# A change to a kernel

A Trainium2 kernel in raw Bass. Each change is traced through the code before it is run; then its result is given, and at the end why.

## The inputs

From the reference program:

~~~python
D_MODEL = 1024
BATCH = 1
SEQ = 1024
DEPTH = 1
DEC_BATCH = 8
DEC_SEQ = 4
PAST_LEN = 2048
PAGE_SIZE = 128
RW_HEADS = 8
RW_HEAD_DIM = 64
RW_WIDTH = RW_HEADS * RW_HEAD_DIM
DECAY_LORA = 64
A_LORA = 64
GATE_LORA = 128
RW_PROJ = 3 * RW_WIDTH + DECAY_LORA + A_LORA + GATE_LORA
RW_SPLITS = (RW_WIDTH, 2 * RW_WIDTH, 3 * RW_WIDTH, 3 * RW_WIDTH + DECAY_LORA, 3 * RW_WIDTH + DECAY_LORA + A_LORA)
LNX_EPS = 64e-5
MLA_HEADS = 8
QK_NOPE = 64
QK_ROPE = 32
V_DIM = 64
Q_LORA = 384
KV_LORA = 256
MLA_WIDTH = MLA_HEADS * V_DIM
MLA_PROJ = Q_LORA + KV_LORA + QK_ROPE
MLA_SCALE = (QK_NOPE + QK_ROPE) ** -0.5
ROPE_THETA = 10000.0
Q_BLOCK = 128
IN_PROJ = MLA_PROJ + RW_PROJ
MIX_WIDTH = RW_WIDTH + MLA_WIDTH
N_MEM = 256
MEM_HEADS = 4
MEM_HEAD_DIM = D_MODEL // MEM_HEADS
MEM_SCALE = MEM_HEAD_DIM ** -0.5
D_FF = 2816
CONV_W = 3
NORM_EPS = 1e-6
kernel_name = 'hymba_rwkv7_mla_memory_convffn_step'
~~~

The reference program's inputs, by name, type and shape:

~~~text
x_prompt: float32 [1, 1024, 1024]
x_sample: float32 [8, 4, 1024]
cache_mla_latent: float32 [1, 160, 128, 256]
cache_mla_krope: float32 [1, 160, 128, 32]
cache_mem_k: float32 [1, 8, 256, 4, 256]
cache_mem_v: float32 [1, 8, 256, 4, 256]
state_rwkv: float32 [1, 8, 8, 64, 64]
state_rwkv_shift: float32 [1, 8, 1792]
state_ffn_conv: float32 [1, 8, 2, 5632]
page_table: int32 [8, 16]
mem_prompt: float32 [1, 256, 1024]
g_mix: float32 [1, 1024]
w_in: float32 [1, 1024, 2464]
q_norm_g: float32 [1, 384]
kv_norm_g: float32 [1, 256]
w_uq: float32 [1, 384, 768]
w_ukv: float32 [1, 256, 1024]
g_mla_out: float32 [1, 512]
rw_mu: float32 [1, 1792]
rw_w0: float32 [1, 512]
rw_w2: float32 [1, 64, 512]
rw_a0: float32 [1, 512]
rw_a2: float32 [1, 64, 512]
rw_g2: float32 [1, 128, 512]
rw_k_k: float32 [1, 512]
rw_k_a: float32 [1, 512]
rw_r_k: float32 [1, 8, 64]
rw_lnx_g: float32 [1, 512]
rw_lnx_b: float32 [1, 512]
w_o: float32 [1, 1024, 1024]
g_mem_q: float32 [1, 1024]
g_mem_kv: float32 [1, 1024]
w_mq: float32 [1, 1024, 1024]
w_mk: float32 [1, 1024, 1024]
w_mv: float32 [1, 1024, 1024]
w_mo: float32 [1, 1024, 1024]
g_ffn: float32 [1, 1024]
w_up: float32 [1, 1024, 5632]
conv_w: float32 [1, 3, 5632]
conv_b: float32 [1, 5632]
w_down: float32 [1, 2816, 1024]
g_final: float32 [1024]
~~~

## The kernel

This version passes the check below. Parts that the changes do not touch are left out, as marked.

~~~python
from contextlib import ExitStack
import numpy as np
import concourse.bass as bass
from concourse import mybir
F32 = mybir.dt.float32
FR = mybir.dt.float32r
I32 = mybir.dt.int32
ALU = mybir.AluOpType
ACT = mybir.ActivationFunctionType
AX = mybir.AxisListType.X
P = 128
D = 1024
TP, NB, TSEQ = 1024, 8, 4
# ... lines 14 to 24 left out
CH = 64
NCH = TP // CH
# ... lines 27 to 58 left out
    same = head[:, None] == head[None, :]
# ... lines 60 to 106 left out
        self.psum = ctx.enter_context(nc.psum_tensor("psum", [P, 8 * 512], F32))
        self.bank = [self.psum[:, i * 512:(i + 1) * 512] for i in range(8)]
    def sb(self, ctx, name, shape, dt=F32):
        return ctx.enter_context(self.nc.sbuf_tensor(name, shape, dt))
    def at(self, base, name, shape, dt=F32, words=0):
        return self.nc.alloc_sbuf_tensor_at(name, shape, dt, offset=base + 4 * words)
# ... lines 113 to 137 left out
        self.k, self.S = k, {x: k.sem(f"{name}_{x}") for x in ("sums", "root", "inv")}
# ... lines 139 to 152 left out
class TokenScale:
    W = C3 // 4
    def __init__(self, k, name, ctx):
        self.k, self.S = k, {x: k.sem(f"{name}_{x}") for x in ("sums", "root", "inv", "wide", "copied")}
# ... lines 157 to 162 left out
    def widen(self, pe, n, bank):
        W = self.W
# ... lines 165 to 170 left out
    def act(self, act):
        act.wait_ge(self.S["sums"], 1)
        act.activation(self.col[0:self.W, :], self.k.bank[7][0:self.W, 0:T // self.W], ACT.Sqrt,
                       bias=self.k.mask("eps", 1, self.W), scale=1.0 / D).then_inc(self.S["root"], 1)
# ... lines 175 to 177 left out
    def dve(self, dve):
        dve.wait_ge(self.S["root"], 1)
        dve.reciprocal(self.col[0:self.W, :], self.col[0:self.W, :]).then_inc(self.S["inv"], 1)
class NextInput:
    def __init__(self, k, name, gain, H, L, sq):
        self.k, self.gain, self.H, self.L, self.sq = k, gain, H, L, sq
        self.S = {x: k.sem(f"{name}_{x}") for x in ("high", "squared", "low", "added")}
# ... lines 185 to 191 left out
    def dve(self, dve, m):
        x = self.k.x[:, bass.ds(m, 1), :]
        dve.wait_ge(self.S["high"], m + 1)
        dve.scalar_tensor_tensor(self.L[:, bass.ds(m, 1), :], x, self.k.vecs[:, bass.ds(VEC[self.gain] + m, 1)],
                                 self.H[:, bass.ds(m, 1), :].bitcast(F32), ALU.mult, ALU.subtract).then_inc(self.S["low"], 1)
# ... lines 197 to 204 left out
def linear_stage(k, name, w, ep, H, L, slot, part, rows=None, nxt=None, then=()):
# ... lines 206 to 208 left out
    with ExitStack() as ctx:
        norm = TokenScale(k, rows, ctx) if rows else None
        with nc.Block() as block:
# ... lines 212 to 257 left out
            def _(dve):
                def rest(m):
                    dve.wait_ge(w_high, m)
                    dve.tensor_tensor(part[:, m % 2, 1], slot[:, m % 2], part[:, m % 2, 0].bitcast(F32), ALU.subtract).then_inc(w_low, 1)
# ... lines 262 to 282 left out
def proj_stage(k, H, L, x, wide, wv_at, mpw_at):
# ... lines 284 to 286 left out
    S = {n: k.sem(f"pj_{n}") for n in (
        "masks", "vecs", "rot", "sh_in", "w_high", "w_low", "high", "squared", "added", "low", "x_sums", "x_root", "x_inv",
        "made", "taken", "n_sq", "n_added", "n_sums", "n_root", "n_inv", "n_done", "rope", "last", "diff", "first", "shifted", "zero")}
# ... lines 290 to 302 left out
    with ExitStack() as ctx:
# ... lines 304 to 306 left out
        with nc.Block() as block:
# ... lines 308 to 431 left out
            def _(dve):
# ... lines 433 to 436 left out
                def prepare(n, i):
                    dve.wait_ge(S["high"], DK * n + i + 1)
                    dve.wait_ge(S["squared"], DK * n + i + 1)
                    dve.scalar_tensor_tensor(third(L[:, i, :], n), third(x[:, i, :], n), k.vec("g_mix", i),
                                             third(H[:, i, :], n).bitcast(F32), ALU.mult, ALU.subtract).then_inc(S["low"], 1)
# ... lines 442 to 446 left out
                def inverse(n):
                    dve.wait_ge(S["x_root"], n + 1)
                    dve.reciprocal(third(k.acc, n), third(k.acc, n)).then_inc(S["x_inv"], 1)
                    dve.wait_ge(S["x_inv"], n + 1)
# ... lines 451 to 486 left out
                def shift(i):
# ... lines 488 to 491 left out
                    dve.tensor_tensor(t[:, :, 1:T], p[:, :, 0:T - 1], p[:, :, 1:T], ALU.subtract).then_inc(S["diff"], 1)
                    dve.tensor_scalar(t[:, :, 0:1], p[:, :, 0:1], -1.0, None, ALU.mult)
                    dve.wait_ge(S["diff"], i + 1)
                    dve.tensor_tensor(t[:, :, TP:T:TSEQ], sh0[:, one, :], p[:, :, TP:T:TSEQ], ALU.subtract).then_inc(S["first"], 1)
# ... lines 496 to 537 left out
def mla_prompt_stage(k, free_y, cq_low, qabs, qrope):
    nc, io = k.nc, k.io
    S = {n: k.sem(f"mp_{n}") for n in (
        "cq_high", "cq_low", "w_high", "w_low", "q_made", "k_made", "v_made", "ukt_made", "qabs_made", "q_taken", "qr_cos", "qr_sin", "qr_taken",
        "k_taken", "v_taken", "masks", "ukt_taken", "qabs_taken", "s_made", "maxed", "m_ready", "e_done", "r_done",
        "t_made", "t_taken", "o_made", "o_taken", "ot_made", "ot_taken", "kr_there", "out")}
# ... lines 544 to 547 left out
    with ExitStack() as ctx:
# ... lines 549 to 564 left out
        with nc.Block() as block:
            @block.sync
            def _(sp):
                def load(h, j):
                    sp.dma_start(uq[:, j], io["w_uq"][bass.ds(h, 1)].rearrange("a p n -> p (a n)")).then_inc(w_in[j], 16)
                    sp.dma_start(ukv[:, j].rearrange("p k n -> p (k n)"),
                                 io["w_ukv"][bass.ds(h, 1)].rearrange("a p n -> p (a n)")).then_inc(w_in[j], 16)
# ... lines 572 to 582 left out
            def _(pool):
                def divide(i, j, free=True):
# ... lines 585 to 591 left out
                    pool.tensor_tensor(uqp[:, j, 1], uq[:, j], uqp[:, j, 0].bitcast(F32), ALU.subtract).then_inc(S["w_low"], 1)
# ... lines 593 to 598 left out
            def _(pe):
# ... lines 600 to 672 left out
                def values(h, i):
                    pe.wait_ge(S["t_taken"], NG * h + GSUM[i] + 2)
                    pe.wait_ge(S["o_taken"], TILES * h + i + 1)
# ... lines 676 to 678 left out
                    mm.then_inc(S["o_made"], 1)
                def outputs(h, g):
                    pe.wait_ge(S["o_taken"], TILES * h + 4 * g + 5)
# ... lines 682 to 777 left out
            def _(dve):
                for n in range(3):
                    for i in range(QK):
                        dve.wait_ge(S["cq_high"], QK * n + i + 1)
                        dve.tensor_tensor(third(cq_low[:, i, :], n), third(cq[:, i, :], n), third(cq_high[:, i, :], n).bitcast(F32),
                                          ALU.subtract).then_inc(S["cq_low"], 1)
                dve.sem_inc(S["o_taken"], 1)
# ... lines 785 to 818 left out
                def head(it, j, follows=True):
                    h = 2 * it + j
                    for i in range(TILES):
# ... lines 822 to 829 left out
                        dve.wait_ge(S["o_made"], TILES * h + i + 1)
                        dve.wait_ge(S["r_done"], TILES * h + i + 1)
                        dve.tensor_scalar(ot[:, i, j * HD:(j + 1) * HD], B[6][:, 0:HD], rinv[:, i:i + 1], None, ALU.mult)\
                           .then_inc(S["o_taken"], 1)
# ... lines 834 to 847 left out
def mla_sample_stage(k, free_y, free_cq, qabs, qrope, gates):
# ... lines 849 to 851 left out
    S = {n: k.sem(f"ms_{n}") for n in (
        "pg", "w", "gates", "kr0", "qd_zero", "qd", "stack", "big", "minus", "new_made", "nsc", "nmax", "nk",
        "tr_made", "tr_taken", "t_made", "t_taken", "u_taken", "s_made", "gm", "rm", "dm", "b_made", "m_ready", "e_done", "l_sum", "l_diag",
        "pn_made", "pn_taken", "pt_made", "pt_taken", "o_made", "o_taken", "ot_made", "r_done", "ot_taken", "uv_made")}
# ... lines 856 to 865 left out
    with ExitStack() as ctx:
# ... lines 867 to 899 left out
        def load_keys(eng, e):
            eng.wait_ge(S["pg"], 16)
            for b in range(NB):
                if b >= NSLOT:
                    eng.wait_ge(S["o_made"], b - NSLOT + 1)
                for n in LOADED[e]:
                    load_page(eng, e, b, b % NSLOT, n)
        with nc.Block() as block:
# ... lines 908 to 921 left out
            def _(pe):
# ... lines 923 to 984 left out
                def outputs(b):
# ... lines 986 to 992 left out
                    pe.matmul(o_ps, pnT[:, :], new[:, :], start=False, stop=True, skip_group_check=True).then_inc(S["o_made"], 1)
                def turn_outputs(b):
                    pe.wait_ge(S["l_diag"], b + 1)
                    pe.wait_ge(S["o_taken"], b + 1)
# ... lines 997 to 1042 left out
            def _(act):
# ... lines 1044 to 1070 left out
                for b in range(NB):
                    for n in range(NQ):
# ... lines 1073 to 1078 left out
                        if n and b < NB - 1:
                            if n == 1 and b + 1 >= NSLOT:
                                act.wait_ge(S["o_made"], b + 2 - NSLOT)
# ... lines 1082 to 1085 left out
            def _(dve):
# ... lines 1087 to 1103 left out
                dve.tensor_tensor(tmp[:, :, 1:T], p[:, :, 0:T - 1], p[:, :, 1:T], ALU.subtract).then_inc(X["diff"], 1)
                dve.tensor_scalar(tmp[:, :, 0:1], p[:, :, 0:1], -1.0, None, ALU.mult)
                dve.wait_ge(X["diff"], 1)
                dve.tensor_tensor(tmp[:, :, TP:T:TSEQ], k.sh0[:, m:RWK, :], p[:, :, TP:T:TSEQ], ALU.subtract).then_inc(X["first"], 1)
# ... lines 1108 to 1131 left out
                def take_outputs(b):
                    dve.wait_ge(S["o_made"], b + 1)
                    dve.tensor_copy(ol[:, :], o_ps).then_inc(S["o_taken"], 1)
# ... lines 1135 to 1162 left out
def rwkv_prep_stage(k, c, a, kk, keep, tail, w2):
    nc, io, rw = k.nc, k.io, k.rw
    B = k.bank
    S = {n: k.sem(f"rp_{n}") for n in (
        "keep", "own", "zero", "half", "tanh", "z_made", "z_taken", "a_made", "a_taken", "kk", "sq", "ss_made",
# ... lines 1168 to 1173 left out
    G, NT = 4, (T + P - 1) // P
    tok = lambda j: slice(j * P, min((j + 1) * P, T))
    piece = lambda n: slice(n * 512, min((n + 1) * 512, T))
    held = lambda n: range(4 * n, min(4 * n + 4, NT))
    rows = lambda j: min(P, T - j * P)
    with ExitStack() as ctx:
# ... lines 1180 to 1195 left out
        row, km = k.at(tail, "mk_row", [P, NM]), k.at(tail, "mk_km", [P, 2, NM], words=NM)
        with nc.Block() as block:
# ... lines 1198 to 1224 left out
            def _(pe):
                ident, ones, ends = k.mask("ident"), k.mask("ones", 1), k.mask("pick", 2)
                def gates(q):
                    for n in range(3):
# ... lines 1229 to 1233 left out
                        if i >= 2:
                            pe.wait_ge(S["a_taken"], i - 1)
# ... lines 1236 to 1254 left out
                def key_scales(q):
                    if q == 0:
                        pe.wait_ge(S["inv"], 2)
                        pe.wait_ge(S["z_taken"], 3 * G)
                        pe.wait_ge(S["a_taken"], 3 * G)
# ... lines 1260 to 1336 left out
            def _(act):
                def gates(q):
                    for n in range(3):
# ... lines 1340 to 1344 left out
                        act.activation(a[:, q, n * C3:(n + 1) * C3], B[2 + i % 2][:, 0:C3], ACT.Tanh,
                                       bias=hb[:, G + q:G + q + 1], scale=0.5).then_inc(S["a_taken"], 1)
# ... lines 1347 to 1417 left out
            def _(dve):
# ... lines 1419 to 1424 left out
                def memory_low(i):
                    dve.wait_ge(M["high"], i + 1)
                    dve.scalar_tensor_tensor(low[:, i, :], mem[:, i, :], k.vec("g_mem_kv", i), high[:, i, :].bitcast(F32),
                                             ALU.mult, ALU.subtract).then_inc(M["low"], 1)
                def rest(s):
                    dve.wait_ge(M["w_high"], s + 1)
                    dve.tensor_tensor(part[:, s % NP, 1], slot[:, s % 2], part[:, s % NP, 0].bitcast(F32), ALU.subtract)\
# ... lines 1432 to 1460 left out
                def keys_scaled(q):
# ... lines 1462 to 1467 left out
                    if q == 0:
                        dve.wait_ge(S["a_taken"], 3 * G)
                    own(dve.tensor_scalar(t[:, :], aq, 1.0, hb[:, 2 * G + q:2 * G + q + 1], ALU.subtract, ALU.mult))
# ... lines 1471 to 1507 left out
                keys_out(7)
                rest(9)
                rest(10)
                keys_scaled(1)
                rest(11)
                rest(12)
                keys_scaled(2)
                mla_added()
                rest(13)
                mla_inverse()
                rest(14)
                keys_scaled(3)
                rest(15)
LEVELS = 6
DECAY = -0.5 * float(np.exp(-0.5))
HALF = slice(0, HD), slice(HD, P)
def tokens(c_, hf):
    return HALF[::-1] if hf and c_ < NCH else HALF
def rwkv_chunk_stage(k, c, b, kk, keep, free_b, free_kk, tail, mh_at):
    nc, io, rw = k.nc, k.io, k.rw
# ... lines 1528 to 1541 stand in the diff
        ex_ = k.sb(ctx, "rc_exp", [P, 2, 3, 4, CH])
        end = k.sb(ctx, "rc_end", [P, 4, 1])
        prev = k.sb(ctx, "rc_prev", [P, 4, CH])
        KR_ = k.sb(ctx, "rc_KR", [P, 2, 4, 2, CH])
        BK_ = k.sb(ctx, "rc_BK", [P, 2, 4, 3, CH])
        A4_ = k.sb(ctx, "rc_A4", [P, 2, 4, 4, CH])
        W_ = k.sb(ctx, "rc_W", [P, 2, 4, 3, CH])
        tm_ = k.sb(ctx, "rc_tm", [P, 2, 4, 4, CH])
        MV_t = k.sb(ctx, "rc_MV", [P, 2, 4, CH])
        WT_t = k.sb(ctx, "rc_WT", [P, 2, 4, CH])
        SA, St, S1 = [k.at(tail, f"rc_{n}", [P, 4, CH], words=4 * CH * i) for i, n in enumerate(("SA", "S", "S1"))]
        mla_high, mla_low = k.mla_high, k.mla_low
        assert nc.sbuf_base <= mh_at
        pairs = lambda hf: (2 * hf, 2 * hf + 1)
        def pe_products(pe, c_):
# ... lines 1557 to 1564 stand in the diff
                        p = 2 * hf + q
                        for h, t in zip(HALF, tokens(c_, hf)):
                            pe.matmul(PX[hf][t, at(256 * q + 128 * j, 128)], BK[h, p, j, :],
                                      KR[h, p].rearrange("p a n -> p (a n)"), start=True, stop=True)
                for hf in range(2):
                    p = 2 * hf + q
                    for h, t in zip(HALF, tokens(c_, hf)):
                        mm = pe.matmul(PV[hf][t, at(L_RAW + 64 * q)], KR[h, p, 0, :], BK[h, p, 0, :], start=True, stop=True)
                    if q:
                        mm.then_inc(S["a_made"], 1)
            if c_:
                pe.wait_ge(S["wt_taken"], 2 * c_)
            for q in range(2):
                for j in range(4):
                    for hf in range(2):
                        p = 2 * hf + q
                        for i, (h, t) in enumerate(zip(HALF, tokens(c_, hf))):
                            mm = pe.matmul(PY[hf][t, at(256 * q + 64 * j)], BK[h, p, j, :] if j < 3 else KR[h, p, 0, :], ident[i],
                                           start=True, stop=True)
                        if q and j == 3:
                            mm.then_inc(S["vt_made"], 1)
        def pe_first_level(pe, c_, levels):
            W, A4, tm = W_[:, c_ % 2], A4_[:, c_ % 2], tm_[:, c_ % 2]
            for hf in range(2):
                i = 2 * c_ + hf + 1
                pe.wait_ge(S["l_taken"], i)
                pe.wait_ge(S["a_taken"], i)
                pe.wait_ge(S["vt_taken"], i)
                for q, p in enumerate(pairs(hf)):
                    if levels > 2:
                        for h in HALF:
                            pe.matmul(PY[hf][h, at(128 * q)], W[h, p, N_, :], A4[h, p, 0, :], start=True, stop=True)
                    for h in HALF:
                        pe.matmul(PY[hf][h, at(128 * q + 64)], A4[h, p, 0, :], W[h, p, N_, :], start=True, stop=True)
                    for h in HALF:
                        mm = pe.matmul(PY[hf][h, at(MV_ + 64 * q)], A4[h, p, 2, :], tm[h, p, 2, :], start=True, stop=True)
                mm.then_inc(S["lev_made"], 1)
        def pe_levels(pe, c_, levels):
            W, tm = W_[:, c_ % 2], tm_[:, c_ % 2]
            for lev in range(1, levels):
                for hf in range(2):
# ... lines 1606 to 1609 left out
                    for q, p in enumerate(pairs(hf)):
                        for h in HALF:
                            mm = pe.matmul(PV[hf][h, at(64 * q)], W[h, p, N_, :], W[h, p, TT_, :], start=True, stop=True)
                        if lev < levels - 2:
                            for h in HALF:
                                pe.matmul(PY[hf][h, at(128 * q)], W[h, p, N_, :], W[h, p, NT_, :], start=True, stop=True)
                        if lev < levels - 1:
                            for h in HALF:
                                mm = pe.matmul(PY[hf][h, at(128 * q + 64)], W[h, p, NT_, :], W[h, p, N_, :], start=True, stop=True)
                    mm.then_inc(S["lev_made"], 1)
            for hf in range(2):
                pe.wait_ge(S["t_taken"], 12 * c_ + 2 * (levels - 1) + hf + 1)
                for q, p in enumerate(pairs(hf)):
                    for h, t in zip(HALF, tokens(c_, hf)):
                        mm = pe.matmul(PY[hf][h, at(WT_ + 64 * q)], tm[t, p, 3, :], W[t, p, TT_, :], start=True, stop=True)
                mm.then_inc(S["wt_made"], 1)
        def exponential(act, c_, sl, n):
            tok = bass.ds(1 + c_ * CH, CH)
# ... lines 1628 to 1636 left out
        def act_common(act, c_, sl, ahead=True, levels=LEVELS):
            W, tm, MV, WT = W_[:, sl], tm_[:, sl], MV_t[:, sl], WT_t[:, sl]
            for hf in range(2):
                pp = slice(2 * hf, 2 * hf + 2)
                act.wait_ge(S["vt_made"], 2 * c_ + hf + 1)
                act.activation(tm[:, pp, :, :].rearrange("p q a n -> p (q a n)"), PY[hf], ACT.Copy).then_inc(S["vt_taken"], 1)
# ... lines 1643 to 1645 left out
            for lev in range(levels - 1):
                for hf in range(2):
                    pp = slice(2 * hf, 2 * hf + 2)
                    act.wait_ge(S["lev_made"], 12 * c_ + 2 * lev + hf + 1)
                    if lev < levels - 2:
                        act.activation(W[:, pp, 0:2, :].rearrange("p q a n -> p q (a n)"), two(PY[hf], 0, 128), ACT.Copy)\
                           .then_inc(S["n_taken"], 1)
                    else:
                        act.activation(W[:, pp, N_, :], two(PY[hf], 0, 128)[:, :, CH:], ACT.Copy).then_inc(S["n_taken"], 1)
                    if lev == 0:
                        act.activation(MV[:, pp, :], two(PY[hf], MV_), ACT.Copy).then_inc(S["mv_taken"], 1)
                if ahead and lev == 0:
                    exponential(act, c_ + 1, 1 - sl, 2)
            if ahead:
                act.wait_ge(S["s_ready"], 4 * (c_ + 1))
                act.activation(end[:, :, :], c[:, :, bass.ds(c_ * CH + CH, 1)], ACT.Exp, scale=DECAY).then_inc(S["end"], 1)
            for hf in range(2):
                pp = slice(2 * hf, 2 * hf + 2)
                act.wait_ge(S["wt_made"], 2 * c_ + hf + 1)
                act.activation(WT[:, pp, :], two(PY[hf], WT_), ACT.Copy).then_inc(S["wt_taken"], 1)
        def decay_before(dve, c_):
            tok = bass.ds(c_ * CH, CH)
            dve.tensor_tensor(prev[:, :, :], c[:, :, tok], keep[:, tok].unsqueeze(1).broadcast_to([P, 4, CH]), ALU.mult)\
               .then_inc(S["prev"], 1)
        def scaled(dve, c_, sl, n):
            tok = bass.ds(c_ * CH, CH)
            KR, BK, ex = KR_[:, sl], BK_[:, sl], ex_[:, sl]
            if n == 0:
                ins = dve.tensor_copy(BK[:, :, 2, :], rw[:, 8:12, tok])
            elif n == 1:
                dve.wait_ge(S["exp"], 3 * c_ + 1)
                ins = dve.tensor_tensor(KR[:, :, 1, :], rw[:, 0:4, tok], ex[:, 0], ALU.mult)
            elif n == 2:
                dve.wait_ge(S["exp"], 3 * c_ + 2)
                ins = dve.scalar_tensor_tensor(BK[:, :, 0, :], b[:, :, tok], 0.5, ex[:, 1], ALU.mult, ALU.mult)
            elif n == 3:
                ins = dve.tensor_tensor(BK[:, :, 1, :], rw[:, 4:8, tok], ex[:, 1], ALU.mult)
            else:
                dve.wait_ge(S["exp"], 3 * c_ + 3)
                ins = dve.tensor_tensor(KR[:, :, 0, :], kk[:, :, tok], ex[:, 2], ALU.mult)
            ins.then_inc(S["bd"], 1)
        def dve_masks(dve, c_, sl, g):
            W, A4 = W_[:, sl], A4_[:, sl]
            for hf in range(2):
                i, pp = 2 * c_ + hf + 1, slice(2 * hf, 2 * hf + 2)
                dve.wait_ge(S["a_made"], i)
                dve.tensor_tensor(W[:, pp, N_, :], two(PV[hf], L_RAW), rm[:, g, 0, :].unsqueeze(1).broadcast_to([P, 2, CH]),
                                  ALU.mult).then_inc(S["l_taken"], 1)
                dve.tensor_tensor(A4[:, pp, :, :].rearrange("p q (j a) n -> p (q j) (a n)", j=2),
                                  PX[hf].rearrange("p (q n) -> p q n", q=4),
                                  rm[:, g, 1:3, :].rearrange("p a n -> p (a n)").unsqueeze(1).broadcast_to([P, 4, P]), ALU.mult)\
                   .then_inc(S["a_taken"], 1)
                dve.wait_ge(S["a_taken"], i)
                dve.scalar_tensor_tensor(W[:, pp, TT_, :], A4[:, pp, 0, :], -1.0,
                                         rm[:, g, 3, :].unsqueeze(1).broadcast_to([P, 2, CH]), ALU.mult, ALU.add)\
                   .then_inc(S["t_taken"], 1)
        def dve_levels(dve, c_, sl, ahead=True, levels=LEVELS):
            W = W_[:, sl]
            for lev in range(1, levels):
                for hf in range(2):
                    pp = slice(2 * hf, 2 * hf + 2)
                    dve.wait_ge(S["lev_made"], 12 * c_ + 2 * lev + hf + 1)
                    dve.wait_ge(S["t_taken"], 12 * c_ + 2 * (lev - 1) + hf + 1)
                    dve.tensor_tensor(W[:, pp, TT_, :], W[:, pp, TT_, :], two(PV[hf], 0), ALU.add)\
                       .then_inc(S["t_taken"], 1)
                if ahead and lev <= 4:
                    scaled(dve, c_ + 1, 1 - sl, lev - 1)
# ... lines 1713 to 1724 stand in the diff
                dve.wait_ge(S["o_made"], 2 * c_ + hf + 1)
# ... lines 1726 to 1736 stand in the diff
                sp.dma_start(rm[:, :, :, :].rearrange("p a b n -> p (a b n)"), io["rwmasks"]).then_inc(S["masks"], 16)
                sp.wait_ge(S["s_ready"], 4 * (NCH + 1))
                for j, h in enumerate(HALF):
                    sp.dma_start(io["o_rwkv_p"].rearrange("(q j) k v -> j k q v", j=2)[j], St[h, :, :]).then_inc(S["out"], 16)
                sp.wait_ge(S["out"], 32)
                sp.wait_ge(k.mem_out, 32)
            @block.gpsimd
            def _(pool):
                pool.memset(St[:, :, :], 0.0).then_inc(S["zero"], 1)
                own = Chain(pool, S["m_own"])
                for c_ in range(NCH):
                    i, n = c_ // 4, c_ % 4 * (T // 4)
                    col = slice(n, n + T // 4)
                    pool.wait_ge(S["s_ready"], 4 * max(c_ + 1, 2))
                    x, high = k.mla[:, i, col], mla_high[:, i, col]
                    own(pool.tensor_tensor(x, x, k.acc[:, col], ALU.mult))
                    own(pool.tensor_tensor(x, x, k.vec("g_mla_out", i).broadcast_to([P, T // 4]), ALU.mult))
                    own(pool.tensor_tensor(high, x, k.mask("ones", 1).broadcast_to([P, T // 4]), ALU.mult))
                    own(pool.tensor_tensor(mla_low[:, i, col], x, high.bitcast(F32), ALU.subtract))
            @block.tensor
            def _(pe):
                def solution(c_):
                    W, MV, WT = W_[:, c_ % 2], MV_t[:, c_ % 2], WT_t[:, c_ % 2]
# ... lines 1760 to 1779 stand in the diff
                    KR, A4, tm = KR_[:, c_ % 2], A4_[:, c_ % 2], tm_[:, c_ % 2]
                    pe.wait_ge(S["sa_taken"], 2 * c_ + 2)
                    for q in range(2):
                        st, o = at(ST_ + 64 * q), at(O_ + 64 * q)
                        each = [(hf, 2 * hf + q, h, t) for hf in range(2) for h, t in zip(HALF, tokens(c_, hf))]
                        for hf, p, h, t in each:
                            pe.matmul(PU[hf][h, st], tm[t, p, 0, :], SA[t, p, :], start=True, stop=False)
# ... lines 1787 to 1796 stand in the diff
                                mm = pe.matmul(PU[hf][h, o], tm[t, p, 2, :], A4[t, p, 3, :], start=False, stop=True)
                            if q:
                                mm.then_inc(S["o_made"], 1)
                pe.wait_ge(S["zero"], 1)
                for c_ in range(NCH):
                    pe_products(pe, c_)
                    if c_:
                        solution(c_ - 1)
                    pe_first_level(pe, c_, LEVELS)
                    if c_:
                        outputs(c_ - 1)
                    pe_levels(pe, c_, LEVELS)
                solution(NCH - 1)
                outputs(NCH - 1)
            @block.scalar
            def _(act):
                def old_state(c_):
                    act.wait_ge(S["s_ready"], 4 * (c_ + 1))
                    act.wait_ge(S["end"], c_ + 1)
                    for p in range(4):
                        act.activation(S1[:, p, :], St[:, p, :], ACT.Copy, scale=end[:, p, :]).then_inc(S["s1"], 1)
# ... lines 1818 to 1820 left out
                with act.Fori(0, NCH // 2 - 1) as i:
# ... lines 1822 to 1824 left out
                old_state(NCH - 2)
                act_common(act, NCH - 1, 1)
                old_state(NCH - 1)
            @block.vector
            def _(dve):
                dve.wait_ge(S["masks"], 16)
                dve.wait_ge(S["zero"], 1)
                dve.sem_inc(S["s_ready"], 4)
                dve.sem_inc(S["o_taken"], 2)
# ... lines 1834 to 1844 left out
                with dve.Fori(0, NCH // 2 - 1) as i:
                    chunk(2 * i + 1, 1)
                    chunk(2 * i + 2, 0)
                chunk(NCH - 1, 1)
                dve_solution(dve, NCH - 1)
                dve_state(dve, NCH - 1)
        SB = k.at(free_b, "rc_SB", [P, 4, NB, CH])
        EX = k.at(free_kk, "rc_EX", [P, 2, NB, CH])
        bm = k.sb(ctx, "rc_bm", [P, NB])
        G = NCH
        KR, A4, W, tm, MV, WT, ex = KR_[:, 0], A4_[:, 0], W_[:, 0], tm_[:, 0], MV_t[:, 0], WT_t[:, 0], ex_[:, 0]
        PT, PS = (PU[0], PV[0], PU[1], PV[1]), (PX[0], PX[1], PX[0], PX[1])
        with nc.Block() as block:
# ... lines 1858 to 1872 left out
            def _(pe):
# ... lines 1874 to 1877 left out
                for p in range(4):
                    pe.wait_ge(S["wt_taken"], 2 * G + p // 2 + 1)
                    ut = PT[p]
                    for h in HALF:
                        pe.matmul(ut[h, at(0)], MV[h, p, :], W[h, p, TT_, :], start=True, stop=True)
                    for n in range(NB):
                        t = slice(n * TSEQ, (n + 1) * TSEQ)
                        for h in HALF:
                            mm = pe.matmul(ut[h, t], SB[h, p, n, :], WT[h, p, t], start=False, stop=True,
# ... lines 1887 to 1893 left out
                    o = ut[:, at(O_)]
                    for h in HALF:
                        pe.matmul(o[h, :], SA[h, p, :], A4[h, p, 1, :], start=True, stop=False)
                    for h in HALF:
                        pe.matmul(o[h, :], tm[h, p, 2, :], A4[h, p, 3, :], start=False, stop=True)
                    for n in range(NB):
                        t = slice(n * TSEQ, (n + 1) * TSEQ)
                        for h in HALF:
                            mm = pe.matmul(o[h, t], SB[h, p, n, :], KR[h, p, 1, t], start=False, stop=True, skip_group_check=True)
                    mm.then_inc(S["o_made"], 1)
# ... lines 1904 to 1912 left out
            def _(act):
                act_common(act, G, 0, False, 2)
                for p in range(4):
                    act.wait_ge(S["sx_made"], p + 1)
                    act.activation(SA[:, p, :], PY[p // 2][:, at(64 * (p % 2))], ACT.Copy).then_inc(S["sx_taken"], 1)
            @block.vector
            def _(dve):
# ... lines 1920 to 1922 left out
                for p in range(4):
# ... lines 1924 to 1928 left out
                    for j, x in enumerate((SA[:, p, :], tm[:, p, 2, :])):
                        dve.tensor_tensor(EX[:, j], x.unsqueeze(1).broadcast_to([P, NB, CH]),
                                          bm[:, :].unsqueeze(2).broadcast_to([P, NB, CH]), ALU.mult).then_inc(S["ex"], 1)
                    dve.wait_ge(S["o_made"], 2 * NCH + p + 1)
                    dve.tensor_copy(c[:, p, 1 + TP:1 + T], PT[p][:, at(O_, TS)])
# ... lines 1934 to 1938 left out
                    dve.tensor_tensor(sb, sb, last.unsqueeze(2).broadcast_to([P, NB, CH]), ALU.mult).then_inc(S["ns_done"], 1)
def out_stage(k, y, spare, m_high, m_low, mh_at, q_slot, q_part):
    nc, io, rw, x, mla = k.nc, k.io, k.rw, k.x, k.mla
    B = k.bank
    S = {n: k.sem(f"ro_{n}") for n in (
        "g2", "sig", "gated", "mean", "c_done", "sq", "var", "root", "inv", "rk", "made", "step", "done",
        "y_high", "y_low", "w_high", "w_low", "u_made", "taken", "n_high", "n_sq", "n_low", "n_added",
        "q_first", "q_second", "q_high", "q_low")}
    G, NS, NW, W, HW = 4, 4, 3, C3 // 4, D // 2
# ... lines 1948 to 1963 left out
        same = [p for p in range(i) if bank(p) == bank(i)]
        return same[-1] if same else None
    with ExitStack() as ctx:
        part = k.sb(ctx, "wo_part", [P, NS, 2, HW], FR)
        with nc.Block() as block:
# ... lines 1969 to 1991 left out
            def _(pe):
                ident, ends = k.masks[0:W, MK["ident"]:MK["ident"] + W], k.mask("pick", 2)
# ... lines 1994 to 1999 left out
                def variances(q):
                    pe.wait_ge(S["sq"], q + 1)
                    for j in range(3 * 4):
                        mm = pe.matmul(B[2][0:W, 8 * j + 2 * q:8 * j + 2 * q + 2], sq[:, q % 2, j * W:(j + 1) * W], ends,
                                       start=True, stop=True)
                    mm.then_inc(S["var"], 1)
                def finish(f):
# ... lines 2007 to 2015 left out
                    for t in range(4):
                        for e in range(2):
                            pe.matmul(B[b][e * HD:(e + 1) * HD, t * W:(t + 1) * W],
                                      vi[0:W, 4 * n + t, 2 * q + e:2 * q + e + 1].broadcast_to([W, HD]), ident, start=True, stop=True)
# ... lines 2020 to 2051 left out
            def _(act):
# ... lines 2053 to 2082 left out
                act.activation(vi[0:W], B[2][0:W, 0:12 * 8].rearrange("p (j n) -> p j n", j=12), ACT.Sqrt,
                               bias=k.mask("lnx_eps", 1, W), scale=1.0 / HD).then_inc(S["root"], 1)
# ... lines 2085 to 2100 left out
            def _(dve):
# ... lines 2102 to 2107 left out
                def rest(s):
                    dve.wait_ge(S["w_high"], s + 1)
                    dve.tensor_tensor(part[:, s % NS, 1], slot[:, s % NW], part[:, s % NS, 0].bitcast(F32), ALU.subtract)\
# ... lines 2111 to 2139 left out
                def y_parts(n):
                    for q in range(G):
                        dve.wait_ge(S["y_high"], G * n + q + 1)
                        dve.tensor_tensor(third(parts[:, 4 + q, 0:T], n), Y(q, n), third(parts[:, q, 0:T], n).bitcast(F32), ALU.subtract)\
                           .then_inc(S["y_low"], 1)
                def following(m):
                    dve.wait_ge(S["n_high"], m + 1)
                    dve.scalar_tensor_tensor(m_low[:, m, :], x[:, m, :], k.vec("g_mem_q", m), m_high[:, m, :].bitcast(F32),
                                             ALU.mult, ALU.subtract).then_inc(S["n_low"], 1)
# ... lines 2149 to 2170 left out
                dve.reciprocal(vi[0:W], vi[0:W]).then_inc(S["inv"], 1)
# ... lines 2172 to 2182 left out
                for i in range(units // 2, units):
# ... lines 2184 to 2187 left out
                    if i == units - 4:
                        dve.wait_ge(S["q_high"], 1)
                        dve.tensor_tensor(q_part[:, 0, 1], q_slot[:, 0], q_part[:, 0, 0].bitcast(F32), ALU.subtract).then_inc(S["q_low"], 1)
                following(DK - 1)
def residual(k):
    def ep(eng, m, n, ps):
        xs = k.x[:, bass.ds(m, 1), n * C3:(n + 1) * C3].rearrange("p a t -> p (a t)")
        return eng.tensor_tensor(xs, xs, ps, ALU.add)
    return ep
def memory_attention_stage(k, q, kmT, vm, H, L, qt, pr, w, slot, part):
# ... lines 2198 to 2201 left out
    names = ("s_made", "maxed", "m_ready", "e_done", "r_done", "p_scaled", "t_made", "t_taken", "o_made", "o_high", "o_taken")
    S = {n: k.sem(f"ma_{n}") for n in names + ("q_there",)}
# ... lines 2204 to 2207 left out
    with ExitStack() as ctx:
# ... lines 2209 to 2223 left out
        with nc.Block() as block:
            @block.sync
            def _(sp):
                def load(b, j):
                    bb = bass.ds(b, 1)
# ... lines 2229 to 2232 left out
                with sp.Fori(1, NB // 2) as it:
                    for j in range(2):
                        sp.wait_ge(Z["o_made"], 2 * it + j - 1)
# ... lines 2236 to 2241 left out
            def _(pe):
# ... lines 2243 to 2257 left out
                def values(i, a):
                    pe.wait_ge(S["t_taken"], 2 * i + a + 2)
                    pe.wait_ge(S["o_taken"], 2 * i + a + 1)
# ... lines 2261 to 2264 left out
                    mm.then_inc(S["o_made"], 1)
                def step(i, j, next1, next2, next3):
                    pe.wait_ge(kv_in[j], 16 * (i - j + 2))
                    pe.wait_ge(Z["o_taken"], i + 1)
# ... lines 2269 to 2287 left out
                    mm.then_inc(Z["o_made"], 1)
# ... lines 2289 to 2293 left out
                pe.wait_ge(Z["o_taken"], N + 1)
# ... lines 2295 to 2298 left out
            def _(act):
                act.sem_inc(S["t_taken"], 1)
                def queries(i, j):
                    act.wait_ge(S["s_made"], i - 1)
                    act.activation(qt[:, j, :, :], q[:, :, bass.ds(i * P, P)], ACT.Copy).then_inc(S["q_there"], 1)
# ... lines 2304 to 2331 left out
                act.wait_ge(Z["o_made"], N - 1)
                act.activation(part[:, 0, 0], slot[:, 0], ACT.Copy).then_inc(w_high, 1)
            @block.vector
            def _(dve):
                dve.sem_inc(S["o_taken"], 2)
                dve.memset(zo[:, :], 0.0).then_inc(Z["o_taken"], 1)
# ... lines 2338 to 2349 left out
                def put(tiles, cols, ps, S, n):
                    dve.wait_ge(S["o_made"], n + 1)
                    dve.tensor_copy(H[:, tiles, cols], ps).then_inc(S["o_high"], 1)
                    dve.wait_ge(S["o_high"], n + 1)
                    dve.tensor_tensor(L[:, tiles, cols], ps, H[:, tiles, cols].bitcast(F32), ALU.subtract).then_inc(S["o_taken"], 1)
                def step(i, j, next1, next2, next3):
# ... lines 2356 to 2372 left out
                    dve.wait_ge(Z["o_made"], i + 1)
                    dve.tensor_tensor(zo[:, :], zo[:, :], z_o, ALU.add).then_inc(Z["o_taken"], 1)
                    if not next1:
                        dve.wait_ge(w_high, 1)
                        dve.tensor_tensor(part[:, 0, 1], slot[:, 0], part[:, 0, 0].bitcast(F32), ALU.subtract).then_inc(w_low, 1)
# ... lines 2378 to 2388 left out
def ffn_stage(k, H, L, hid, hid_full):
# ... lines 2390 to 2396 left out
    S = {n: k.sem(f"ff_{n}") for n in (
        "past_in", "zero", "w_high", "w_low", "up_made", "up_taken", "past", "u_free", "c_first", "c_mid", "c_done", "cap", "tanh",
        "g_done", "hid_full", "hid_high", "hid_low", "down_made", "down_taken",
        "squared", "added", "out")}
# ... lines 2401 to 2403 left out
    with ExitStack() as ctx:
# ... lines 2405 to 2414 left out
        with nc.Block() as block:
# ... lines 2416 to 2473 left out
            def _(act):
# ... lines 2475 to 2491 left out
                def first_tap(i, j):
# ... lines 2493 to 2502 left out
                    act.activation(cv[:, j, :], u[:, j, 2:U], ACT.Identity, bias=k.vecs[:, bass.ds(b0, 1)],
                                   scale=k.vecs[:, bass.ds(w2, 1)]).then_inc(S["c_first"], 1)
# ... lines 2505 to 2545 left out
            def _(dve):
# ... lines 2547 to 2552 left out
                def rest(dst, j, n_tile):
                    dve.wait_ge(S["w_high"], n_tile + 1)
                    dve.tensor_tensor(dst[:, 1], slot[:, j], dst[:, 0].bitcast(F32), ALU.subtract).then_inc(S["w_low"], 1)
# ... lines 2556 to 2586 left out
                def multiply(i, q, buf, between=lambda n: None):
# ... lines 2588 to 2601 left out
                    dve.tensor_tensor(low, full, high.bitcast(F32), ALU.subtract).then_inc(S["hid_low"], 1)
# ... lines 2603 to 2841 left out
~~~

## The check

Each version is built for the chip and then run in the instruction-level simulator with its race detector on. The run must end, and the outputs must be finite and agree with the reference within bounds. A version can fail by a data race, a semaphore race, a deadlock, NaN or inf, wrong values, a read of memory that it has not written, or a refusal by the build. The simulator fills memory that was never written with NaN and refuses most reads of bytes that still belong to an earlier tile. The race detector takes semaphore waits and drains, with what follows from them, as order. Queue order serves between TensorE's matmuls and transposes, except in the row-tile case below; on another engine it does not order a compute instruction's write after an earlier compute instruction's read, whatever the distance. It also counts as data races, when nothing orders them, two engines on one PSUM bank and 32-partition quadrant, reads included; two matmuls from different row tiles of one tiling mode into one bank and quadrant; and two Pool instructions in which different Q7 cores both read or both write the same 16 partitions, the cores being counted from each operand's start partition. A wait on an engine's compute instruction covers its earlier compute instructions. Most reads of SBUF or PSUM bytes last written under another tensor's name are refused, padding included.

## Change 1, to the kernel above

~~~diff
--- before.py
+++ after.py
@@ -1528,14 +1528,13 @@
     S = {n: k.sem(f"rc_{n}") for n in (
         "masks", "zero", "prev", "exp", "bd", "a_made", "vt_made", "a_taken", "l_taken", "vt_taken",
         "lev_made", "n_taken", "t_taken", "mv_taken", "wt_made", "wt_taken", "sa_made", "sa_taken",
-        "o_made", "o_taken", "sa_first", "o_first", "end", "s1", "s_ready", "out",
+        "o_made", "o_taken", "end", "s1", "s_ready", "out",
         "ut_made", "ut_taken", "m_own", "sb_in", "sx_made", "sx_taken", "ex", "ns_made", "sum", "ns_done")}
     NT_, N_, TT_ = 0, 1, 2
     PX, PY, PV, PU = [[k.bank[4 * hf + n] for hf in range(2)] for n in range(4)]
     two = lambda bank, lo, w=CH: bank[:, lo:lo + 2 * w].rearrange("p (q n) -> p q n", q=2)
     at = lambda n, w=CH: slice(n, n + w)
     L_RAW, MV_, WT_, SA_, ST_, O_ = 128, 256, 384, 0, 128, 256
-    SA2_, O2_ = 0, 128
     ident = [k.masks[h, MK["ident"] + j * HD:MK["ident"] + (j + 1) * HD] for j, h in enumerate(HALF)]
     with ExitStack() as ctx:
         rm = k.sb(ctx, "rc_masks", [P, 2, 4, CH])
@@ -1557,8 +1556,6 @@
             sl = c_ % 2
             KR, BK = KR_[:, sl], BK_[:, sl]
             pe.wait_ge(S["bd"], 5 * (c_ + 1))
-            if 2 <= c_ < NCH:
-                pe.wait_ge(S["o_taken"], 2 * c_)
             for q in range(2):
                 for j in range(2):
                     for hf in range(2):
@@ -1713,12 +1710,9 @@
                     if lev == 4:
                         scaled(dve, c_ + 1, 1 - sl, 4)
         def dve_solution(dve, c_):
-            dve.wait_ge(S["sa_made"], 2 * c_ + 1)
-            dve.tensor_scalar(SA[:, 0:2, :], two(PU[0], SA_), -1.0, None, ALU.mult).then_inc(S["sa_taken"], 1)
-            dve.wait_ge(S["sa_made"], 2 * c_ + 2)
-            dve.tensor_scalar(SA[:, 2:4, :], two(PU[1], SA_), -1.0, None, ALU.mult).then_inc(S["sa_first"], 1)
-            dve.wait_ge(S["sa_first"], c_ + 1)
-            dve.tensor_tensor(SA[:, 2:4, :], SA[:, 2:4, :], two(PX[1], SA2_), ALU.subtract).then_inc(S["sa_taken"], 1)
+            for hf in range(2):
+                dve.wait_ge(S["sa_made"], 2 * c_ + hf + 1)
+                dve.tensor_scalar(SA[:, 2 * hf:2 * hf + 2, :], two(PU[hf], SA_), -1.0, None, ALU.mult).then_inc(S["sa_taken"], 1)
         def dve_state(dve, c_):
             dve.wait_ge(S["s1"], 4 * (c_ + 1))
             for hf in range(2):
@@ -1726,11 +1720,7 @@
                 for q, p in enumerate(pairs(hf)):
                     dve.scalar_tensor_tensor(St[:, p, :], PU[hf][:, at(ST_ + 64 * q)], end[:, p, :], S1[:, p, :],
                                              ALU.mult, ALU.add).then_inc(S["s_ready"], 1)
-                out = c[:, 2 * hf:2 * hf + 2, bass.ds(1 + c_ * CH, CH)]
-                dve.tensor_copy(out, two(PU[hf], O_)).then_inc(S["o_first"] if hf else S["o_taken"], 1)
-                if hf:
-                    dve.wait_ge(S["o_first"], c_ + 1)
-                    dve.tensor_tensor(out, out, two(PX[hf], O2_), ALU.add).then_inc(S["o_taken"], 1)
+                dve.tensor_copy(c[:, 2 * hf:2 * hf + 2, bass.ds(1 + c_ * CH, CH)], two(PU[hf], O_)).then_inc(S["o_taken"], 1)
         with nc.Block() as block:
             @block.sync
             def _(sp):
@@ -1760,20 +1750,15 @@
                     pe.wait_ge(S["s_ready"], 4 * (c_ + 1))
                     pe.wait_ge(S["o_taken"], 2 * (c_ + 1))
                     pe.wait_ge(S["wt_taken"], 2 * c_ + 2)
-                    inverse = lambda hf, q, t: pe.matmul(PU[hf][t, at(SA_ + 64 * q)], W[t, 2 * hf + q, TT_, :], MV[t, 2 * hf + q, :],
-                                                         start=True, stop=(hf == 1))
                     for q in range(2):
-                        for t in tokens(c_, 1):
-                            inverse(1, q, t)
-                    pe.wait_ge(S["a_taken"], 2 * min(c_ + 2, NCH))
-                    for q in range(2):
-                        for t in tokens(c_, 0):
-                            inverse(0, q, t)
-                        for hf in (0, 1) if q else (1, 0):
-                            p = 2 * hf + q
-                            out = PX[hf][:, at(SA2_ + 64 * q)] if hf else PU[hf][:, at(SA_ + 64 * q)]
+                        for hf in range(2):
+                            for t in tokens(c_, hf):
+                                pe.matmul(PU[hf][t, at(SA_ + 64 * q)], W[t, 2 * hf + q, TT_, :], MV[t, 2 * hf + q, :],
+                                          start=True, stop=False)
+                        for hf in range(2):
                             for h, t in zip(HALF, tokens(c_, hf)):
-                                mm = pe.matmul(out[t, :], WT[h, p, :], St[h, p, :], start=(hf == 1), stop=True)
+                                mm = pe.matmul(PU[hf][t, at(SA_ + 64 * q)], WT[h, 2 * hf + q, :], St[h, 2 * hf + q, :],
+                                               start=False, stop=True)
                             if q:
                                 mm.then_inc(S["sa_made"], 1)
                 def outputs(c_):
@@ -1787,10 +1772,9 @@
                         for hf, p, h, t in each:
                             pe.matmul(PU[hf][h, st], tm[t, p, 1, :], tm[t, p, 2, :], start=False, stop=True)
                         for hf, p, h, t in each:
-                            out = PX[hf][h, at(O2_ + 64 * q)] if hf else PU[hf][h, o]
-                            pe.matmul(out, St[h, p, :], KR[h, p, 1, :], start=True, stop=(hf == 1))
+                            pe.matmul(PU[hf][h, o], St[h, p, :], KR[h, p, 1, :], start=True, stop=False)
                         for hf, p, h, t in each:
-                            pe.matmul(PU[hf][h, o], SA[t, p, :], A4[t, p, 1, :], start=(hf == 1), stop=False)
+                            pe.matmul(PU[hf][h, o], SA[t, p, :], A4[t, p, 1, :], start=False, stop=False)
                         for hf in range(2):
                             p = 2 * hf + q
                             for h, t in zip(HALF, tokens(c_, hf)):
~~~

### Trace

1. Hunks in order.
- H1: removes the semaphores `sa_first` and `o_first`.
- H2: removes `SA2_`, `O2_` (columns 0 and 128 of `PX[1]`).
- H3: `pe_products` loses `pe.wait_ge(S["o_taken"], 2 * c_)` for 2 <= c_ < 16.
- H4: `dve_solution` becomes one `tensor_scalar` per hf, `PU[hf]` columns 0:128 into `SA`, one `sa_taken` each.
- H5: `dve_state` copies `two(PU[hf], O_)` into `c`, one `o_taken` per hf; the add from `PX[1]` goes.
- H6: `solution` accumulates `W·MV` (start=True) and `WT·St` (start=False) in `PU[hf][t, at(SA_ + 64*q)]` for both hf; the wait on `a_taken` goes.
- H7: `outputs` accumulates all three output products in `PU[hf][h, o]`.

2. Banks and partitions. `PX, PY, PV, PU` take `bank[4*hf + n]`: PX is banks 0, 4; PY 1, 5; PV 2, 6; PU 3, 7. `HALF` is partitions 0:64 (call it A) and 64:128 (B), with HD = 64. For c_ < NCH = 16, `tokens(c_, 0)` is (A, B) and `tokens(c_, 1)` is (B, A). The operands' start partition gives the row tile and the output's start partition the column tile. For hf = 0, h equals t throughout. For hf = 1, h and t are opposite.

3. H1, H2. The printed uses of `sa_first`, `o_first`, `SA2_`, `O2_` all lie in hunks H4 to H7 and are removed there. No name dangles in the printed lines.

4. Counts, H4 and H5. `sa_made`: for q = 1 the last matmul of each hf increments, two per chunk; dve waits 2c_+1 and 2c_+2, so 1, 2 at c_ = 0, then 15, 16 at c_ = 7, and 31, 32 at c_ = 15. `sa_taken` is still two per chunk, matching `pe.wait_ge(S["sa_taken"], 2 * c_ + 2)`. `o_taken` starts at 2 and gains two per chunk; `solution(c_)` waits for 2(c_+1), that is `dve_state(c_-1)` complete. Every wait remains reachable; removing waits adds no cycle.

5. H3, removed `o_taken` wait. Does `pe_products(c_)` overwrite `PX[1]` under a reader? The wait guarded the read `two(PX[hf], O2_)` of `dve_state(c_-2)`, which is gone. The remaining reader is `dve_masks(c_-1)`, and `pe_first_level(c_-1)` waits `a_taken` >= 2(c_-1)+2 before `pe_products(c_)` is queued. That line closes it. Slot c_%2 of KR and BK is read after `bd` >= 5(c_+1), unchanged.

6. H6, removed `a_taken` wait. It protected the writes into `PX[1]`, which no longer exist. `solution` now touches only banks 3 and 7. Their dve readers are `dve_solution(c_-1)` and `dve_state(c_-1)`; a wait on `o_taken` >= 2(c_+1) covers both, being on the later vector instruction. Bank 3 is read by dve after `sa_made` 2c_+1 while the tensor engine still writes bank 7 only; different banks, no conflict.

7. H6, written-bits. The Trainium skill, "PSUM — Partial Sum Buffer", states that a first matmul clears the bits of the whole bank on the quadrants it writes. For q = 0 the start=True matmul and the start=False matmul into columns 0:64 follow each other with no other start on that bank and half. For q = 1 the start clears the bits of columns 0:64, whose group is complete; the data stays. The sums are right if the writes land in order.

8. H6, row tiles, solution(0), q = 0. The sequence is:
- m1: row A, out bank 3, A. m2: row B, bank 3, B.
- m3: t = B, `W[t,...]`, `MV[t,...]`, row B, out bank 7, B. m4: row A, bank 7, A.
- m5: row A, bank 3, A. m6: row B, bank 3, B.
- m7: h = A, t = B: `WT[h,...]`, `St[h,...]` on row A, out `PU[1][t, ...]`, bank 7, partitions 64:128.
- m8: row B, out bank 7, partitions 0:64.

Bank 3 is always written row A to half A and row B to half B. In bank 7, m3 (row tile 64) and m7 (row tile 0) write quadrants 2 and 3, columns 0:64; m4 (row 0) and m8 (row 64) write quadrants 0 and 1. All have K = 64 and M = 64, one tiling mode. Is anything between m3 and m7 besides queue order? The three waits of `solution` stand before m1. The `sa_made` increment comes only at q = 1 and the tensor engine does not wait on it. The check does not accept queue order between two matmuls from different row tiles of one tiling mode into one bank and quadrant, and counts them as a race when nothing else orders them. The same PSUM page states that different row tiles must not access one bank at once, that software must synchronise them, and that such writes gave error 1004 when measured. The removed code sent the `WT·St` product for hf = 1 to `PX[1]`, keeping each bank half on one row tile between waits. The pair m3, m7 is unordered on every schedule.

9. H7, outputs(0), q = 0, hf = 1, h = A, t = B. `tm[t,...]·SA[t,...]` and `tm·tm` run on row B into bank 7, half A. Then `St[h,...]·KR[h,...]` runs on row A into `PU[1][h, o]`, bank 7, half A, columns 256:320. Then `SA[t,...]·A4[t,...]` runs on row B, same target. No wait follows `sa_taken` inside the loop, so this is a second race of the same kind, met later. The written-bits are sound: the `st` group is complete before the start=True on `o`, and the two following matmuls accumulate.

10. Operands. H4 and H5 each read one PSUM input on the vector engine and write SBUF; shapes are [128, 2, 64]. Each matmul output is [64, 64] fp32 inside one bank. The columns read, 0:128 and 256:384 of PU, are fully written over q = 0, 1 and both halves before the read. No space grows. Whether the builder checks a group whose members use different row tiles is not shown by the printed lines, and the Trainium skill does not say.

11. Sample block. With G = NCH, `tokens` returns `HALF` unswapped, and its printed matmuls use h for operands and output. Its waits such as `o_made` at 2*NCH + p + 1 = 33 onward match unchanged counts. Part of that block is left out.

12. Weighing. Counts, removed waits and written-bits close. Steps 8 and 9 give certain faults: matmuls from row tiles 0 and 64 into bank 7 on the same quadrants with only queue order between them. The first is m3 against m7 in `solution(0)`, issued during trip c_ = 1. The forecast is that the race detector reports a PSUM data race there.

Verdict before the run: it fails with a data race (chance of passing: 5 in 100).

### Result

The version failed with a data race.

~~~text
PsumBankConflict: PSUM bank conflict (core 0): PE WRITE(psum) and the earlier PE WRITE(psum) both use PSUM bank 7, partitions 64-95, and nothing orders them: the earlier instruction is PE instruction #4105 and engine PE is only synchronized with PE instructions through #4046. PSUM collision: two Tensor Engine matmuls from different row tiles (stationary operands at SBUF partitions 64 and 0, tiling mode 64x64) write the same PSUM bank quadrant (partitions 64-127 and 64-127) without ordering. The PE array runs different row tiles of one tiling mode concurrently; on trn2 this is NRT error 1004 (PSUM_COLLISION) at 4 or more fp32 columns per matmul and silently wrong sums at 1-2 columns.
Prior Instruction I-10571 :  PE Matmult out=[dt.float32@psum_set+265728:[[4096, 64], [1, 64]]] in=[dt.float32@rc_MV_set+32896:[[512, 64], [1, 64]], dt.float32@rc_W_set+98816:[[1536, 64], [1, 64]]] start_tensor_calc=True stop_tensor_calc=False tile_size=(64, 64) tile_position=(64, 64) 
Current Instruction I-10575 :  PE Matmult out=[dt.float32@psum_set+265728:[[4096, 64], [1, 64]]] in=[dt.float32@rc_S_10132_set+128:[[256, 64], [1, 64]], dt.float32@rc_WT_set+128:[[512, 64], [1, 64]]] start_tensor_calc=False stop_tensor_calc=True tile_size=(64, 64) tile_position=(0, 64) 
~~~

## Trying a fix

Steps 8 and 9 found it: I-10571 is m3, the `W`·`MV` matmul on rows 64, and I-10575 is m7, `WT`·`St` on rows 0, both into bank 7, partitions 64-127. Each row-tile switch needs a completion wait: three in `solution`, including q = 0 to 1, and four in `outputs`.

~~~diff
--- before.py
+++ after.py
@@ -1529,5 +1529,5 @@
         "masks", "zero", "prev", "exp", "bd", "a_made", "vt_made", "a_taken", "l_taken", "vt_taken",
         "lev_made", "n_taken", "t_taken", "mv_taken", "wt_made", "wt_taken", "sa_made", "sa_taken",
-        "o_made", "o_taken", "end", "s1", "s_ready", "out",
+        "o_made", "o_taken", "turned", "end", "s1", "s_ready", "out",
         "ut_made", "ut_taken", "m_own", "sb_in", "sx_made", "sx_taken", "ex", "ns_made", "sum", "ns_done")}
     NT_, N_, TT_ = 0, 1, 2
@@ -1746,4 +1746,9 @@
             @block.tensor
             def _(pe):
+                turns = []
+                def turn(mm):
+                    mm.then_inc(S["turned"], 1)
+                    turns.append(1)
+                    pe.wait_ge(S["turned"], len(turns))
                 def solution(c_):
                     W, MV, WT = W_[:, c_ % 2], MV_t[:, c_ % 2], WT_t[:, c_ % 2]
@@ -1754,6 +1759,7 @@
                         for hf in range(2):
                             for t in tokens(c_, hf):
-                                pe.matmul(PU[hf][t, at(SA_ + 64 * q)], W[t, 2 * hf + q, TT_, :], MV[t, 2 * hf + q, :],
-                                          start=True, stop=False)
+                                mm = pe.matmul(PU[hf][t, at(SA_ + 64 * q)], W[t, 2 * hf + q, TT_, :], MV[t, 2 * hf + q, :],
+                                               start=True, stop=False)
+                        turn(mm)
                         for hf in range(2):
                             for h, t in zip(HALF, tokens(c_, hf)):
@@ -1762,4 +1768,6 @@
                             if q:
                                 mm.then_inc(S["sa_made"], 1)
+                            elif hf:
+                                turn(mm)
                 def outputs(c_):
                     KR, A4, tm = KR_[:, c_ % 2], A4_[:, c_ % 2], tm_[:, c_ % 2]
@@ -1771,7 +1779,9 @@
                             pe.matmul(PU[hf][h, st], tm[t, p, 0, :], SA[t, p, :], start=True, stop=False)
                         for hf, p, h, t in each:
-                            pe.matmul(PU[hf][h, st], tm[t, p, 1, :], tm[t, p, 2, :], start=False, stop=True)
+                            mm = pe.matmul(PU[hf][h, st], tm[t, p, 1, :], tm[t, p, 2, :], start=False, stop=True)
+                        turn(mm)
                         for hf, p, h, t in each:
-                            pe.matmul(PU[hf][h, o], St[h, p, :], KR[h, p, 1, :], start=True, stop=False)
+                            mm = pe.matmul(PU[hf][h, o], St[h, p, :], KR[h, p, 1, :], start=True, stop=False)
+                        turn(mm)
                         for hf, p, h, t in each:
                             pe.matmul(PU[hf][h, o], SA[t, p, :], A4[t, p, 1, :], start=False, stop=False)
~~~

Each wait counts the tensor engine's last matmul before a switch and so covers the earlier ones. A chunk makes seven turns, so `turned` ends at 112, and each wait follows its own increment, so none can deadlock. The final q = 0 output products and the q = 1 state products share a row tile. Accumulation flags and the `sa_made` and `o_made` counts stay. The remaining risk is a fault that the removed waits into `PX[1]` had hidden. Chance of passing: 88 in 100.

The patched version passed the check.

The run bears out that the seven waits per chunk clear the race; the patched version was not run on a chip. It cures the fault and keeps the merged accumulation, but each wait also holds back hf = 0 matmuls, which never change row tile within a bank half. "Each row-tile switch needs a completion wait" is too wide: m1 to m2 switches row tile with no wait, because the two write different quadrants of bank 3. The switch in bank 7 from `outputs` to the next `solution` needs no added wait either, because the wait on `o_taken` already orders it. No run tested the `outputs` waits alone.

## Why change 1 failed

Two matmuls from different row tiles of one tiling mode may not write one bank and quadrant with only queue order between them. The rule comes from the check, and the Trainium skill, "PSUM — Partial Sum Buffer", agrees. Before the change the hf = 1 products `WT·St` and `St·KR` went to `PX[1]`, away from those in `PU[1]`.

A run on the chip would be at risk too: that page measured error 1004 at four or more fp32 columns, and these matmuls write 64.

The trace in hindsight. Step 8 decided it. One phrase in step 6 is false: "still writes bank 7 only". `pe_first_level` follows `solution` without waiting on `sa_taken` and writes `PY`, banks 1 and 5; bank 3 stays free of conflict. The counts of steps 4, 5 and 11 recount correctly. The doubt in step 10 is settled: the build accepted a group that spans two row tiles, and the patched version, which keeps such groups, passed. The second race of step 9 was never reached by the failing run; the patched version has waits at its row-tile switches. Step 11 rested partly on left-out lines; the patched version ran to the end and nothing failed in the sample block.

To carry over. When a change merges matmuls into one PSUM accumulation group or bank, list for each the operands' start partition beside the output's bank and quadrants. Matmuls from two row tiles of one tiling mode that write one bank and quadrant need a wait on the earlier one's completion, or other order that the check accepts, between them. Otherwise give them separate banks or quadrants.
